# A change to a kernel

A Trainium2 kernel in raw Bass. Each change is traced through the code before it is run; then its result is given, and at the end why.

## The inputs

From the reference program:

~~~python
D_MODEL = 1024
BATCH = 1
SEQ = 512
DEPTH = 2
CHUNK = 64
N_A_LAYERS = DEPTH // 2
N_B_LAYERS = DEPTH - N_A_LAYERS
GMLP_BLOCK = 128
GMLP_WIDTH = D_MODEL
GMLP_GROUPS = 8
GMLP_GROUP_DIM = GMLP_WIDTH // GMLP_GROUPS
ATTN_HEADS = 16
HEAD_DIM = D_MODEL // ATTN_HEADS
LEFT_CHUNKS = 8
BAND_CHUNKS = LEFT_CHUNKS + 1
BAND = BAND_CHUNKS * CHUNK
REL_CLIP = 256
FFN_HIDDEN = 4 * D_MODEL
RMS_EPS = 1e-6
LN_EPS = 1e-5
NEG_INF = -1e30
DEPTH_2 = 1
Q_BLOCK = 128
ROPE_THETA = 10000.0
EPS = 1e-6
GN_EPS = 1e-5
NEG_BIG = -1e30
A_HEADS = 8
A_HEAD_DIM = 64
IDX_HEADS = 8
IDX_DIM = 64
TOPK_MAX = 256
A_WIDTH = A_HEADS * A_HEAD_DIM
R_HEADS = 4
R_QK_DIM = 128
R_V_DIM = 256
R_WIDTH = R_HEADS * R_V_DIM
D_FF = 2816
PLE_DIM = 256
IN_WIDTH = sum(IN_SPLITS)
_drawn_inputs = setup_inputs
def setup_inputs(seed=0):
    out = dict(first_inputs(seed))
    for name, value in second_inputs(seed + 1).items():
        if name != "x":
            out[name + "_2"] = value
    return out
def setup_inputs(seed=0):
    import zlib
    import numpy as np
    out = dict(_drawn_inputs(seed))
    spreads = {}
    factors = {'a_ln_b': 6.324,
     'ffn1_norm_2': 8.0,
     'mix_norm_2': 4.918,
     'ret_gn_2': 8.0,
     'ffn2_norm_2': 8.0,
     'ple_norm_2': 64.0,
     'p_2': 3.166,
     'w_ple_gate_2': 4.689,
     'w_ple_proj_2': 3.167}
    for name, (base, spread) in spreads.items():
        noise = np.random.default_rng([zlib.crc32(name.encode()), seed]).standard_normal(out[name].shape)
        drawn = base * np.exp(spread * noise) if base else spread * noise
        out[name] = __import__('jax').numpy.asarray(drawn.astype(out[name].dtype))
    for name, factor in factors.items():
        out[name] = (out[name] * factor).astype(out[name].dtype)
    return out
~~~

## The kernel

This version passes the check below. Parts that the changes do not touch are left out, as marked.

~~~python
from contextlib import ExitStack, contextmanager
import concourse.bass as bass
from concourse import mybir
F32 = mybir.dt.float32
F32R = mybir.dt.float32r
I32 = mybir.dt.int32
ALU = mybir.AluOpType
ACT = mybir.ActivationFunctionType
AX = mybir.AxisListType.X
P = 128
SEQ = 512
D = 1024
DT = D // P
TT = SEQ // P
SLOTS = 4
# ... lines 16 to 43 left out
    last = groups_of(FFN_B)[-1] * P
# ... lines 45 to 60 left out
    for first, end, zero in WIDE:
# ... lines 62 to 72 left out
class Count:
    def __init__(self, sem, n=0):
        self.sem, self.n, self.terms = sem, n, []
    def now(self, back=0):
        value = self.n - back
        for i, per in self.terms:
            if per:
                value = i * per + value
        return value
    def next(self, k=1):
        self.n += k
        return self.now()
# ... lines 85 to 96 left out
def program(nc, xT, weights, gains, cols, bs, wsT, rel, pos, ident_d, decay, pT, out):
    with ExitStack() as ctx:
# ... lines 99 to 102 left out
        VT = at("VT", 16, [P, TT, D])
# ... lines 104 to 175 left out
        PS = ctx.enter_context(nc.psum_tensor("PS", [P, 8, SEQ], F32))
# ... lines 177 to 182 left out
        evacuated = sem("evacuated")
        pool_go, act_go, dve_go = sem("pool_go"), sem("act_go"), sem("dve_go")
        in_gain, in_const, in_gmlp = sem("in_gain"), sem("in_const"), sem("in_gmlp")
        in_x = [sem(f"in_x{t}") for t in range(DT)]
        in_pos, in_decay, in_p = sem("in_pos"), sem("in_decay"), sem("in_p")
        in_bias = [sem(f"in_bias{a}") for a in range(2)]
        out_written = sem("out_written")
        ones_set = sem("ones_set")
        x_ready = sem("x_parts_ready")
        h_ready = sem("hidden_parts_ready")
        residual = sem("residual_ready")
        sq_ready = sem("squares_ready")
        ss_ready = sem("square_sum_ready")
        xh_ready = sem("high_ready")
        stat_ready = sem("stat_ready")
        root_ready = sem("root_ready")
        ri_ready = sem("rinv_ready")
        spread_ready, ri_copied = sem("rinv_spread"), sem("rinv_copied")
        half_out, half_square = sem("last_tile_half_out"), sem("last_square_half")
        half_spread, half_residual = sem("branch_rinv_half_spread"), sem("residual_half_ready")
        to_act, act_out = sem("to_act"), sem("act_out")
        dve_self, act_self = sem("dve_self"), sem("act_self")
        v_normed, gate_done, gate_read = sem("v_normed"), sem("gate_done"), sem("gate_read")
        ws_masked, rows_done, bias_ready = sem("ws_masked"), sem("ws_row_sums_done"), sem("gate_bias_ready")
        s_done2, x_done, e_done = sem("pair_scores_done"), sem("pair_biased"), sem("pair_exp_done")
        p_done, t_done2, pt_done = sem("pair_probs_ready"), sem("pair_transposed"), sem("pair_probs_t_ready")
        pv_done2, o_high, o_low = sem("pair_values_done"), sem("pair_high_ready"), sem("pair_low_ready")
        avw_done, index_ready = sem("avw_transposed"), sem("index_inputs_ready")
        index_done, relu_done, index_added = sem("index_done"), sem("relu_done"), sem("index_added")
        turned, rotated = sem("rotation_cosine_done"), sem("rotated")
        scores_masked, work_copied = sem("index_scores_masked"), sem("top_work_copied")
        ret_s, ret_p = sem("ret_scores_done"), sem("ret_decayed")
        ret_y, ret_mv, ret_sd = sem("ret_y_done"), sem("ret_variance"), sem("ret_root")
        ret_n, ret_t = sem("ret_normed"), sem("ret_transposed")
        ret_g, ret_c = sem("ret_gate_ready"), sem("ret_gated")
        ret_high, ret_low = sem("ret_high_ready"), sem("ret_low_ready")
        sums_inverted, first_scaled = sem("sparse_sums_inverted"), sem("sparse_first_scaled")
        ya_high, ya_low = sem("sparse_high_ready"), sem("sparse_low_ready")
        ga_ready, gb_ready = sem("merge_gate_a_ready"), sem("merge_gate_b_ready")
        merged, mg_high, mg_low = sem("merged"), sem("merged_high_ready"), sem("merged_low_ready")
        def gain(g, t):
            return GAIN[:, g * DT + t:g * DT + t + 1]
        def col(c):
            return COL[:, c:c + 1]
        def gated_low(g):
            return GL0[:, g, :] if g < 4 else GL1[:, g - 4, :]
        def merge_gate(f):
            return GA0[:, f, :] if f < 4 else GA1[:, f - 4, :]
        def swapped(n):
# ... lines 232 to 237 stand in the diff
            if s < DT * TT - 4:
                return None if s % 2 else FIRST["att_kq"] + SLOTS + s // 2
            return FIRST["att_out"] + 2 + s - (DT * TT - 4)
        def kq_bank(n):
            return 2 + n % 2 + (4 if n < FIRST["att_kq"] + 2 else 0)
        def n_of(t):
            return P * (t + 1)
        def off(t):
            return P * (t * (t + 1) // 2)
        widths = unit_widths()
        def weights_of(u):
            k = weight_slot(u)
            if k < SLOTS:
                return WH[:, k, :], WL[:, k, :]
            high = WLA[:, k - SLOTS, :] if u < 24 else \
                WHB[:, k - SLOTS, :] if 116 <= u < 120 else WH2[:, k - SLOTS, :]
            low = WLB[:, k - SLOTS, :] if 116 <= u < 120 else WLX[k - SLOTS] if 124 <= u < 128 else                 WL2[:, k - SLOTS, :]
            return high, low
        def pool_splits(u):
            return u >= UNITS or any(first <= u < end for first, end in POOL_RANGES)
        block = ctx.enter_context(nc.Block())
        @block.sync
        def _(sp):
            split = Count(weights_split)
            u = column = 0
            for times, widths in weight_plan():
                per = sum(widths)
                def body(i):
                    c = column
                    for s, w in enumerate(widths):
                        slot = (u + s) % SLOTS
                        if u == 0:
                            for t in ((0,), (1, 2), (3, 4), (5, 6))[s]:
                                sp.dma_start(H[:, t, :], xT[:, t, :]).then_inc(in_x[t], 16)
                        sp.wait_ge(weights_split, split.next())
                        src = weights[:, c:c + w] if i is None else weights[:, bass.ds(i * per + c, w)]
                        sp.dma_start(RAW[:, slot, 0:w], src).then_inc(landed[slot], 16)
                        c += w
                    if u == 0:
                        sp.dma_start(H[:, DT - 1, :], xT[:, DT - 1, :]).then_inc(in_x[DT - 1], 16)
                if times == 1:
                    body(None)
                else:
                    with loop(sp, times, [(split, len(widths))]) as i:
                        body(i)
                u += times * len(widths)
                column += times * per
# ... lines 285 to 326 left out
        def _(pe):
            pe.sem_inc(units_done, SLOTS)
            split = Count(weights_split, SLOTS)
            bank = Count(evacuated)
            xr, hr = Count(x_ready), Count(h_ready)
            ss, ri, xp = Count(ss_ready), Count(ri_ready), Count(xh_ready)
            def product(tiles, xh, xl, ready=None, after=None):
                u = split.n - SLOTS
                pe.wait_ge(weights_split, split.next())
                if u in SPARE:
                    bank.next()
                else:
                    pe.wait_ge(evacuated, bank.next())
                for k in range(tiles):
                    if ready is not None:
                        pe.wait_ge(ready.sem, ready.now(back=tiles - 1 - k))
# ... lines 343 to 347 left out
                        after(k)
            def three_passes(bank_, u, w, xh, xl, k, stop):
                high, low = weights_of(u)
                nc.tensor.matmul(PS[:, bank_, :], high[:, w], xh[:, k, :], start=(k == 0), stop=False)
                nc.tensor.matmul(PS[:, bank_, :], high[:, w], xl[:, k, :], start=False, stop=False)
                return nc.tensor.matmul(PS[:, bank_, :], low[:, w], xh[:, k, :], start=False, stop=stop)
            def together(*units, before_last=None, high=None):
                first = split.n - SLOTS
                deepest = max(tiles for tiles, *_ in units)
                for k in range(deepest):
                    if k == deepest - 1 and before_last:
                        before_last()
                    if high:
                        pe.wait_ge(xh_ready, high(k))
                        w = slice(k * P, k * P + P)
                        for s, (tiles, xh, xl, ready) in enumerate(units):
                            if k == 0:
                                pe.wait_ge(weights_split, split.next())
                                pe.wait_ge(evacuated, bank.next())
                            for n, part in enumerate(weights_of(first + s)):
                                nc.tensor.matmul(PS[:, (first + s) % SLOTS, :], part[:, w], xh[:, k, :],
                                                 start=(k == 0 and n == 0), stop=False)
                        pe.wait_ge(ready.sem, ready.now(back=tiles - 1 - k))
                        for s, (tiles, xh, xl, ready) in enumerate(units):
                            last = nc.tensor.matmul(PS[:, (first + s) % SLOTS, :], weights_of(first + s)[0][:, w],
                                                    xl[:, k, :], start=False, stop=(k == tiles - 1))
                            if k == tiles - 1:
                                last.then_inc(units_done, 1)
                        continue
                    for s, (tiles, xh, xl, ready) in enumerate(units):
                        kk = k - (deepest - tiles)
                        if k == 0:
                            pe.wait_ge(weights_split, split.next())
                            pe.wait_ge(evacuated, bank.next())
                        if kk < 0:
                            continue
                        if all(ready is not before for *_, before in units[:s]):
                            pe.wait_ge(ready.sem, ready.now(back=tiles - 1 - kk))
                        w = slice(kk * P, kk * P + P)
                        last = three_passes((first + s) % SLOTS, first + s, w, xh, xl, kk, kk == tiles - 1)
                        if kk == tiles - 1:
                            last.then_inc(units_done, 1)
            def products(xh, xl, ready=None, before_last=None):
                if ready is not None:
                    together(*[(DT, xh, xl, ready)] * 3, before_last=before_last)
                    for s in range(5):
                        product(DT, xh, xl)
                else:
# ... lines 396 to 402 stand in the diff
                    pe.wait_ge(weights_split, split.next())
# ... lines 404 to 417 stand in the diff
            def token_major_half(ready=None, before_last=None, high_now=None):
                first = split.n
                for q in range(4):
                    high, low = weights_of(split.n - SLOTS)
                    pe.wait_ge(weights_split, split.next())
                    if q == 0:
                        pe.wait_ge(evacuated, bank.next(4))
                    for kk in range(2):
                        k = 2 * q + kk
                        if k == DT - 1 and before_last:
                            before_last()
                        w = slice(kk * SEQ, kk * SEQ + SEQ)
                        if high_now:
                            pe.wait_ge(xh_ready, high_now(k))
                        for passes in ((XH, high), (XH, low)), ((XL, high),):
                            if ready is not None and passes[0][0] is XL:
                                pe.wait_ge(ready.sem, ready.now(back=DT - 1 - k))
                            for j in range(TT):
                                tok = slice(j * P, j * P + P)
                                for x, wt in passes:
                                    last = nc.tensor.matmul(PS[:, (first + j) % SLOTS, :], x[:, k, tok], wt[:, w],
                                                            start=(k == 0 and x is XH and wt is high),
                                                            stop=(k == DT - 1 and x is XL))
                    last.then_inc(units_done, 1)
            def products_token_major(ready=None, before_last=None, high_now=None):
                if ready is not None:
                    token_major_half(ready, before_last, high_now)
                    spread(5)
                    token_major_half()
                else:
                    with loop(pe, 2, [(split, 4), (bank, 4)]):
                        token_major_half()
            def stat():
                pe.wait_ge(ss_ready, ss.next(DT))
                for j in range(TT):
                    last = nc.tensor.matmul(PS[:, 6, j:j + 1], SS[:, j * P:j * P + P], ONES[:, 0:1],
                                            start=True, stop=True)
                last.then_inc(stat_ready, 1)
            def spread(bank_):
                pe.wait_ge(ri_ready, ri.next())
                for j in range(TT):
                    last = nc.tensor.matmul(PS[:, bank_, j * P:j * P + P],
                                            RT[:, TT + j:TT + j + 1].to_broadcast([P, P]), IDENT[:],
                                            start=True, stop=True)
                last.then_inc(spread_ready, 1)
            def keep_busy(times, src):
                for k in range(times if src is not None else 0):
                    nc.tensor.matmul(PS[:, 7, :], src[:, 0, 0:P], src[:, k % 2, :], start=True, stop=True)
            branches = Count(half_square)
            def branch_stat():
# ... lines 468 to 473 left out
                for j in range(TT):
                    if j == 0:
                        pe.wait_ge(half_square, halves)
                    if j == 2:
                        pe.wait_ge(sq_ready, ss.now())
# ... lines 479 to 492 left out
            def ffn(tiles, gated):
                sizes = groups_of(tiles)
                ups = 2 if gated else 1
                def group(size, first=False):
                    if first:
                        together(*[(DT, XH, XL, xr)] * SLOTS, before_last=stat, high=lambda k: xp.now() + k + 1)
# ... lines 499 to 507 left out
                with loop(pe, len(sizes) - 2, [(split, per), (bank, per), (hr, DT)]):
                    group(DT)
                group(sizes[-1])
            def first_half():
                for k in range(DT):
# ... lines 513 to 518 left out
                    for x, wt in (XH, high), (XL, high), (XH, low):
                        if x is XL:
                            pe.wait_ge(x_ready, k + 1)
                        if wt is low:
                            pe.wait_ge(weights_split, q + 1 + SLOTS)
                        for j in range(TT):
                            last = nc.tensor.matmul(PS[:, j, :], x[:, k, j * P:j * P + P], wt[:, w],
                                                    start=(k == 0 and x is XH and wt is high),
                                                    stop=(k == DT - 1 and wt is low))
                    if k % 2 == 1:
                        last.then_inc(units_done, 1)
            def second_half():
                for q in range(4):
# ... lines 532 to 534 left out
                    for j in range(TT):
                        if q == 0 and j == 2:
                            pe.wait_ge(root_ready, 1)
                        for kk in range(2):
                            k = 2 * q + kk
                            w = slice(kk * SEQ, kk * SEQ + SEQ)
                            for x, wt in (XH, high), (XH, low), (XL, high):
                                last = nc.tensor.matmul(PS[:, 4 + j, :], x[:, k, j * P:j * P + P], wt[:, w],
                                                        start=(k == 0 and x is XH and wt is high),
# ... lines 544 to 554 left out
            def row_sums():
                pe.wait_ge(ws_masked, 1)
                pe.wait_ge(evacuated, TT + 2 + SLOTS)
                for half in range(2):
                    last = nc.tensor.matmul(PS[:, 4 + half, :], ONES[:],
                                            WST[:, half * 4:half * 4 + 4, :].rearrange("p g i -> p (g i)"),
                                            start=True, stop=True)
                last.then_inc(rows_done, 1)
            def spatial(g):
# ... lines 564 to 568 left out
                for n in range(TT):
                    last = nc.tensor.matmul(PS[:, 4 + g % 4, n * P:n * P + P], VT[:, n, g * P:g * P + P],
# ... lines 571 to 604 left out
            split.n, bank.n, xr.n = FIRST["ffn_a0"] + SLOTS, FIRST["ffn_a0"], 2 * DT
# ... lines 606 to 612 left out
            token_major_half(xr, stat, lambda k: xp.now() + k + 1)
            spread(5)
            half_by_banks()
# ... lines 616 to 674 left out
            def pair_values(s):
# ... lines 676 to 679 left out
                for k in range(t + 1):
                    for hh in range(2):
                        last = nc.tensor.matmul(PS[hh * HD:hh * HD + HD, p % 2, t * P:t * P + P],
                                                VT[:, k, (2 * p + hh) * HD:(2 * p + hh) * HD + HD],
# ... lines 684 to 704 left out
                out_low(n, DT - 1).then_inc(units_done, 1)
            split.n, bank.n = out0 + 3 + SLOTS, out0 + 3
            for n in range(out0 + 3, out0 + DT):
                pe.wait_ge(weights_split, split.next())
                pe.wait_ge(evacuated, bank.next())
                for k in range(DT):
                    out_high(n, k)
                    last = out_low(n, k)
                last.then_inc(units_done, 1)
            stat_and_spread(OH)
            xp.n = 5 * DT
            xr.next(DT)
            ffn(FFN_A, False)
            stat_and_spread(HH)
            xp.n = 6 * DT
            xr.next(DT)
            ffn(FFN_B, True)
            xr.next(DT)
            xp.n = 7 * DT
            together(*[(DT, XH, XL, xr)] * 3, before_last=stat, high=lambda k: xp.now() + k + 1)
            spread(5)
            for s in range(3):
                product(DT, XH, XL)
            avw = FIRST["mix_heads"] + 5
            def transpose_avw():
                pe.wait_ge(evacuated, avw + 1 + SLOTS)
                for j in range(TT):
                    last = nc.tensor.transpose(PS[:, 7, j * P:j * P + P], T[:, 2, j * P:j * P + P], IDENT[:])
                last.then_inc(avw_done, 1)
            def index_pair(m):
                t, a = divmod(m, PAIRS)
                if m == 0:
                    pe.wait_ge(rotated, 5)
                if m == 1:
                    pe.wait_ge(index_ready, 1)
                if m >= 2:
                    pe.wait_ge(relu_done, 2 * m - 2)
                for hh in range(2):
                    r = slice(hh * HD, hh * HD + HD)
                    nc.tensor.matmul(PS[:, 4 + m % 2 * 2 + hh, 0:n_of(t)], AQIQ[r, 4 + a, t * P:t * P + P],
                                     IK[r, 0:n_of(t)], start=True, stop=True).then_inc(index_done, 1)
            def beside_heads(j):
                if j == 3:
                    transpose_avw()
                if j % 2 == 1 and 0 <= j // 2 - 1 < TT * PAIRS:
                    index_pair(j // 2 - 1)
            for s in range(5):
# ... lines 752 to 759 stand in the diff
                    pe.wait_ge(weights_split, u + 1 + SLOTS)
                    pe.wait_ge(evacuated, evacuations + SLOTS)
                last = three_passes(2 + u % 2, u, slice(k * P, k * P + P), XH, XL, k, k == DT - 1)
                if k == DT - 1:
                    last.then_inc(units_done, 1)
            def ret_gate(n):
                for k in range(DT):
                    two_bank_tile(rg0 + n, k, rg0 - 3 if n == 0 else rg0 + n - 1)
            def ret_scores(h):
                pe.wait_ge(rotated, 12 + 2 * h)
                if h:
# ... lines 771 to 776 stand in the diff
                                     R1[:, 2 * h, k * P:SEQ], start=True, stop=True).then_inc(ret_s, 1)
            def ret_values(h):
                if h:
                    pe.wait_ge(ret_low, 2 * h)
                else:
                    pe.wait_ge(evacuated, rg0 - 1 + SLOTS)
                for t in range(TT):
                    pe.wait_ge(ret_p, TT * h + t + 1)
                    for k in range(t + 1):
                        last = nc.tensor.matmul(PS[:, t // 2, t % 2 * 256:t % 2 * 256 + 256],
                                                T[:, k, (t - k) * P:(t - k + 1) * P],
                                                VT[:, k, h * 256:h * 256 + 256], start=(k == 0), stop=(k == t))
                    last.then_inc(ret_y, 1)
            def ret_transposes(h):
                for c in range(2):
                    for t in range(TT):
                        if c == 0:
                            pe.wait_ge(ret_n, TT * h + t + 1)
                        last = nc.tensor.transpose(PS[:, ret_bank(c), t * P:t * P + P],
                                                   YN[:, t, c * P:c * P + P], IDENT[:])
                    last.then_inc(ret_t, 1)
            ret_scores(0)
            for h in range(4):
                ret_gate(2 * h)
                ret_values(h)
                ret_gate(2 * h + 1)
                if h < 3:
                    ret_scores(h + 1)
                ret_transposes(h)
            first_step, last_step = DT * TT, DT * TT + PAIRS * TT
            def sparse_scores(s):
                p, t = divmod(s - first_step, TT)
                if s == first_step:
                    pe.wait_ge(ret_p, 4 * TT)
                pe.wait_ge(x_done, 2 * s)
                for hh in range(2):
                    r = slice(hh * HD, hh * HD + HD)
                    nc.tensor.matmul(PS[:, 4 + hh, 0:n_of(t)], AQIQ[r, p, t * P:t * P + P],
                                     AK[r, 0:n_of(t)], start=True, stop=True).then_inc(s_done2, 1)
            def sparse_transposes(s):
                t = (s - first_step) % TT
                if s == first_step:
                    pe.wait_ge(ret_low, DT)
                for hh in range(2):
                    if hh == 0:
                        pe.wait_ge(first_scaled, s - first_step + 1)
                    else:
                        pe.wait_ge(p_done, first_step + s + 1)
# ... lines 825 to 855 left out
            def branch_b_product():
                u = split.n - SLOTS
                pe.wait_ge(weights_split, split.next())
                pe.wait_ge(evacuated, bank.next())
# ... lines 860 to 867 left out
            split.n, bank.n = FIRST["merge"] + SLOTS, FIRST["merge"]
# ... lines 869 to 890 left out
        def _(act):
# ... lines 892 to 910 left out
            def last_square(src, ready):
                act.wait_ge(ss_ready, sq.now(back=1))
# ... lines 913 to 918 left out
            def square(src):
                if sq.n >= 2:
                    act.wait_ge(ss_ready, sq.now(back=1))
# ... lines 922 to 948 left out
            def copy_rinv(bank=5):
                act.wait_ge(spread_ready, sp_.next())
                S.activation(RI[:], PS[:, bank, :], ACT.Copy).then_inc(ri_copied, 1)
# ... lines 952 to 1005 left out
            def gelu_values(half):
                act.wait_ge(units_done, (half + 1) * SLOTS + SLOTS)
                for j in range(TT):
                    S.activation(VT[:, j, half * SEQ:half * SEQ + SEQ], PS[:, half * 4 + j, :],
# ... lines 1010 to 1030 left out
            for j in range(TT):
                S.activation(VT[:, j, :], VT[:, j, :], ACT.Identity, bias=NMX[:, j:j + 1],
# ... lines 1033 to 1066 left out
            def load_bias(p):
                h = slice(2 * p, 2 * p + 2)
                to = slice(p % 2 * 2, p % 2 * 2 + 2)
                act.dma_start(BIAS[CH:P, to, :], rel[CH:P, h, :]).then_inc(in_bias[p % 2], 16)
                act.dma_start(BIAS[0:CH, to, 0:SEQ - CH], rel[0:CH, h, 0:SEQ - CH]).then_inc(in_bias[p % 2], 16)
# ... lines 1072 to 1123 left out
            def swap_halves(n, u, half):
                act.wait_ge(turned, n + 1)
                if n >= 2:
                    act.wait_ge(rotated, n - 1)
                src = PS[:, u % SLOTS, :]
                for b in range(0, P, half):
                    o = b + half if b // half % 2 == 0 else b - half
                    last = S.activation(swapped(n)[o:o + half, :], src[b:b + half, :], ACT.Copy)
# ... lines 1132 to 1135 left out
            def relus(first, last):
                for n in range(first, last):
# ... lines 1138 to 1141 left out
                    S.activation(RELU[:, n % 4, 0:n_of(t)], PS[:, 4 + n % 4, 0:n_of(t)], ACT.Relu)\
                     .then_inc(relu_done, 1)
# ... lines 1144 to 1154 left out
            act.wait_ge(rotated, 18)
            act.dma_start(DECAY[:], decay).then_inc(in_decay, 16)
            rg0, ga0 = FIRST["ret_gate"], FIRST["merge_a"]
            def ret_silu(n):
                act.wait_ge(evacuated, rg0 + n + 1 + SLOTS)
# ... lines 1160 to 1247 left out
        def _(dve):
# ... lines 1249 to 1260 left out
            def unit(shift=0):
                bank = bank_of(done.n - SLOTS + shift)
                dve.wait_ge(units_done, done.next())
                return PS[:, bank, :]
# ... lines 1265 to 1274 left out
            def add_square(first):
                if not first:
                    dve.wait_ge(ss_ready, ss.now())
# ... lines 1278 to 1300 left out
            def branch_rinv():
                dve.wait_ge(root_ready, rr.now() + 1)
# ... lines 1303 to 1310 left out
            def post_and_pre(g_out, gs, m, end):
                branch_rinv()
                for n, half in enumerate(HALVES):
                    dve.wait_ge(half_spread, spreads.next())
                    z = T[:, 2, half]
                    link(V.tensor_tensor(z, m[:, 0, half], PS[:, 4 + n, 0:SEQ // 2], ALU.mult))
                    V.scalar_tensor_tensor(H[:, 0, half], z, gain(g_out, 0), H[:, 0, half], ALU.mult, ALU.add)\
                     .then_inc((half_residual, residual)[n], 1)
                for t in range(1, DT + 1):
# ... lines 1320 to 1327 left out
                    if t < DT:
                        dve.wait_ge(dve_self, me.now())
# ... lines 1330 to 1351 left out
            def ffn(first, tiles, gated, tail, tables=False):
# ... lines 1353 to 1365 left out
                def gated_units(u, n, turn):
                    for s in range(n):
# ... lines 1368 to 1372 left out
                        dve.wait_ge(evacuated, done.now())
# ... lines 1374 to 1421 left out
            def half_step(u, gs):
                for t in range(DT + 1):
# ... lines 1424 to 1429 left out
                    if t < DT:
                        dve.wait_ge(evacuated, done.now())
# ... lines 1432 to 1446 left out
            def value_stats(half):
                for j in range(TT):
                    dve.wait_ge(evacuated, half * TT + j + 1 + SLOTS)
                    V.bn_stats(BN[:, j, half, :], VT[:, j, half * SEQ:half * SEQ + SEQ]).then_inc(dve_self, 1)
# ... lines 1451 to 1457 left out
            for j in range(TT):
                dve.wait_ge(dve_self, me.now(back=TT - 1 - j))
# ... lines 1460 to 1469 left out
                for g in range(DT):
                    V.scalar_tensor_tensor(BS[:, g, :], PS[:, 4 + g // 4, g % 4 * P:g % 4 * P + P], col(C_LNB + g),
                                           BS[:, g, :], ALU.mult, ALU.add).then_inc(bias_ready, 1)
            def gate(g):
                dve.wait_ge(gate_done, g + 1)
                if g == 0:
                    dve.wait_ge(bias_ready, DT)
                if g >= 2:
                    dve.wait_ge(to_act, 2 + g - 1)
                t = T[:, 2 + g % 2, :]
                V.scalar_tensor_tensor(t.rearrange("p (n i) -> p n i", i=P),
                                       PS[:, 4 + g % 4, :].rearrange("p (n i) -> p n i", i=P), col(C_LNG + g),
                                       BS[:, g:g + 1, :].to_broadcast([P, TT, P]), ALU.mult, ALU.add)\
                 .then_inc(gate_read, 1)
                dve.wait_ge(act_out, 2 + g)
                dve.wait_ge(gate_read, g + 1)
                V.tensor_tensor(R1[:, g, :], t, R1[:, g, :], ALU.mult).then_inc(to_act, 1)
            def gated_low_part(g):
                dve.wait_ge(xh_ready, xh.next())
                V.tensor_tensor(gated_low(g), R1[:, g, :], GH[:, g, :].bitcast(F32), ALU.subtract)\
                 .then_inc(x_ready, 1)
            for f in range(DT):
                if f >= 2:
                    dve.wait_ge(act_out, f)
                V.tensor_tensor(T[:, f % 2, :], unit(), RI[:], ALU.mult).then_inc(evacuated, 1)
                if f == 0:
                    gate_bias()
                for g in ((), (), (), (0, 1, 2), (3,), (4,), (5,), (6,))[f]:
                    gate(g)
                if f == 6:
                    for g in range(3):
                        gated_low_part(g)
                if f < 7:
                    for u in ((12, 13), (14, 15), (16, 17), (18,), (19,), (20,), (21,))[f]:
                        split_low(u)
            gated_low_part(3)
            gate(7)
            for g in range(4, DT):
                if g == DT - 1:
                    split_low(22)
                gated_low_part(g)
            split_low(23)
            ao.n = 1 + DT
            branch(FIRST["gmlp_out"], False, m=M0)
            post_and_pre(G_MIX0_OUT, x_parts(G_FFN0), M0, FIRST["ffn_a0"])
            rinv()
            ffn(FIRST["ffn_a0"], FFN_A, False, lambda u: branch(u, True))
# ... lines 1517 to 1535 stand in the diff
                dve.wait_ge(units_done, done.next())
                V.tensor_tensor(KQ[:, p % 2, :], PS[:, kq_bank(kq0 + 2 * p), :], RI[:], ALU.mult).then_inc(evacuated, 1)
            def take_q(p):
                dve.wait_ge(units_done, done.next())
                V.scalar_tensor_tensor(KQ[:, 2 + p % 2, :], PS[:, kq_bank(kq0 + 2 * p + 1), :], HD ** -0.5, RI[:], ALU.mult, ALU.mult)\
                 .then_inc(evacuated, 1)
            def low_output(p):
                dve.wait_ge(o_high, p + 1)
                t = slice(p * P, p * P + P)
                V.tensor_tensor(OL[:, :, t], PS[:, p % 2, :].rearrange("p (t n) -> p t n", t=TT),
                                OH[:, p, :].rearrange("p (t n) -> p t n", t=TT).bitcast(F32), ALU.subtract)\
                 .then_inc(o_low, 1)
            take_k(0)
            take_q(0)
            for s in range(DT * TT):
                p, t = divmod(s, TT)
                n = n_of(t)
                if t == 0:
                    dve.wait_ge(in_bias[p % 2], 32 * (p // 2 + 1))
                for hh in range(2):
                    c = s % 2 * 2 + hh
                    dve.wait_ge(s_done2, 2 * s + hh + 1)
                    if s >= 2:
                        dve.wait_ge(t_done2, 2 * s - 3 + hh)
                    V.tensor_tensor_reduce(PROB[:, s % 2, hh, 0:n], PS[:, 4 + hh, 0:n],
                                           BIAS[:, p % 2 * 2 + hh, SEQ - n:SEQ],
                                           -1.0, 3e38, ALU.add, ALU.min, NMX[:, c:c + 1]).then_inc(x_done, 1)
                if t == 1 and p < DT - 1:
                    take_k(p + 1)
                if t == 3 and p < DT - 1:
                    take_q(p + 1)
                if t == 1 and p:
                    low_output(p - 1)
                for hh in range(2):
                    c = s % 2 * 2 + hh
                    x = PROB[:, s % 2, hh, 0:n]
                    dve.wait_ge(e_done, 2 * s + hh + 1)
                    link(V.reciprocal(RECX[:, c:c + 1], SUMX[:, c:c + 1]))
                    V.tensor_scalar(x, x, RECX[:, c:c + 1], None, ALU.mult).then_inc(p_done, 1)
                if ahead_of(s) is not None:
                    split_low(ahead_of(s))
            low_output(DT - 1)
            for v in (6, 7):
                split_low(out0 + v)
            branch(FIRST["att_out"], False, m=M2, shift=2)
            post_and_pre(G_MIX1_OUT, x_parts(G_FFN1), M2, FIRST["ffn_a1"])
            rinv()
# ... lines 1583 to 1592 left out
            def cosine_part(n, cos, scale):
                if n >= 2:
                    dve.wait_ge(rotated, n - 1)
                V.scalar_tensor_tensor(T[:, n % 2 * 2, :], unit(), scale, cos, ALU.mult, ALU.mult).then_inc(turned, 1)
            def sine_part(n, dst, sin, scale):
# ... lines 1598 to 1600 left out
                V.tensor_tensor(dst, swapped(n), T[:, n % 2 * 2, :], ALU.add).then_inc(rotated, 1)
# ... lines 1602 to 1607 left out
            dve.wait_ge(dve_self, me.next(2))
            sine_part(4, IK[:], SIN64, 1.0)
            dve.wait_ge(rotated, 4)
            V.tensor_tensor(T[:, 2, :], unit(), RI[:], ALU.mult).then_inc(evacuated, 1)
            dve.wait_ge(avw_done, 1)
            link(V.tensor_copy(AVW[:].rearrange("p t n -> p (t n)"), PS[:, 7, :]))
            V.tensor_scalar(AVW[:, :, HD:HD + 8], AVW[:, :, HD:HD + 8], 8 ** -0.5, None, ALU.mult)\
             .then_inc(index_ready, 1)
            dve.wait_ge(index_ready, 1)
            def index_adds(t, first, last):
                s = SC[:, off(t):off(t) + n_of(t)]
                for h in range(first, last):
                    n = 8 * t + h
                    w = AVW[:, t, HD + h:HD + h + 1]
                    dve.wait_ge(relu_done, n + 1)
                    if h == 0:
                        V.tensor_scalar(s, RELU[:, n % 4, 0:n_of(t)], w, None, ALU.mult).then_inc(index_added, 1)
                    else:
                        dve.wait_ge(index_added, n)
                        V.scalar_tensor_tensor(s, RELU[:, n % 4, 0:n_of(t)], w, s, ALU.mult, ALU.add)\
                         .then_inc(index_added, 1)
                if last == 8:
                    dve.wait_ge(index_added, 8 * t + 8)
                    V.memset(s[0:CH, n_of(t) - CH:n_of(t)], NEG).then_inc(scores_masked, 1)
            def take(first, rounds):
                for r in range(first, first + rounds):
                    t = 1 + r // 16
                    if r % 16 == 0:
                        dve.wait_ge(work_copied, t)
                    work = MK[:, off(t):off(t) + n_of(t)]
                    link(V.max(TOP[:], work))
                    link(V.match_replace(work, TOP[:], work, TAKEN))
            index_adds(0, 0, 8)
            for t in range(TT):
                cosine_part(5 + t, COS64, HD ** -0.5)
                if t < TT - 1:
                    index_adds(t + 1, 0, 4)
                else:
                    take(0, 2)
                sine_part(5 + t, AQIQ[:, t, :], SIN64, HD ** -0.5)
                if t < TT - 1:
                    index_adds(t + 1, 4, 8)
            cosine_part(9, COS64, 1.0)
            take(2, 2)
            sine_part(9, AK[:], SIN64, 1.0)
            for n in range(8):
                scale = 1.0 if n % 2 == 0 else P ** -0.5
                cosine_part(10 + n, COS128, scale)
# ... lines 1656 to 1664 stand in the diff
                link(V.tensor_scalar(ok, ok, 0.5 * NEG, None, ALU.is_gt))
                if t:
                    link(V.scalar_tensor_tensor(ok, MK[:, c], 0.5 * TAKEN, ok, ALU.is_lt, ALU.mult))
                V.tensor_scalar(MK[:, c], ok, -NEG, NEG, ALU.mult, ALU.add).then_inc(dve_self, 1)
                me.next()
            rg0, ga0 = FIRST["ret_gate"], FIRST["merge_a"]
            dve.wait_ge(in_decay, 16)
            def ret_decay(h):
                for k in range(TT):
                    n, at_ = SEQ - k * P, 256 if k == 3 else 0
                    dve.wait_ge(ret_s, TT * h + (k + 1 if k < 2 else TT))
                    V.tensor_tensor(T[:, k, 0:n], PS[:, 4 + min(k, 2), at_:at_ + n], DECAY[:, h, 0:n],
                                    ALU.mult).then_inc(ret_p, 1)
            def two_bank_unit(u, dst):
                dve.wait_ge(units_done, done.next())
                assert done.n == u + 1 + SLOTS
                V.tensor_tensor(dst, PS[:, 2 + u % 2, :], RI[:], ALU.mult).then_inc(evacuated, 1)
            def ret_norm(h):
                y = [PS[:, t // 2, t % 2 * 256:t % 2 * 256 + 256] for t in range(TT)]
                for t in range(TT):
                    if t % 2 == 0:
                        dve.wait_ge(ret_y, TT * h + t + 2)
                    V.bn_stats(BN[:, t, 0, :], y[t]).then_inc(dve_self, 1)
                    me.next()
                for t in range(TT):
                    dve.wait_ge(dve_self, me.now(back=TT - 1 - t))
                    last = V.bn_aggr(MV[:, t, :], BN[:, t, 0, :])
                last.then_inc(ret_mv, 1)
                dve.wait_ge(ret_sd, h + 1)
                link(V.reciprocal(RSD[:], SD[:]))
                for t in range(TT):
                    V.tensor_scalar(YN[:, t, :], y[t], MV[:, t, 0:1], RSD[:, t:t + 1],
                                    ALU.subtract, ALU.mult).then_inc(ret_n, 1)
            def ret_gated(h):
                for c in range(2):
                    f = 2 * h + c
                    y = PS[:, ret_bank(c), :]
                    dve.wait_ge(ret_t, f + 1)
                    dve.wait_ge(ret_g, f + 1)
                    V.tensor_tensor(y, y, GT[:, f % 4, :], ALU.mult).then_inc(ret_c, 1)
                for c in range(2):
                    f = 2 * h + c
                    dve.wait_ge(ret_c, f + 1)
                    dve.wait_ge(ret_high, f + 1)
                    V.scalar_tensor_tensor(RL[:, :, f * P:f * P + P],
                                           PS[:, ret_bank(c), :].rearrange("p (t n) -> p t n", t=TT), gain(G_RET, f),
                                           RH[:, f, :].rearrange("p (t n) -> p t n", t=TT).bitcast(F32),
                                           ALU.mult, ALU.subtract).then_inc(ret_low, 1)
            ret_decay(0)
            for h in range(4):
                two_bank_unit(rg0 + 2 * h, GT[:, 2 * h % 4, :])
# ... lines 1716 to 1719 left out
                two_bank_unit(rg0 + 2 * h + 1, GT[:, (2 * h + 1) % 4, :])
# ... lines 1721 to 1723 left out
            dve.wait_ge(dve_self, me.now())
# ... lines 1725 to 1755 left out
            for f in range(DT):
# ... lines 1757 to 1766 left out
                dve.wait_ge(evacuated, done.now())
# ... lines 1768 to 1787 left out
            for t in range(DT):
# ... lines 1789 to 1792 left out
                dve.wait_ge(evacuated, done.now())
# ... lines 1794 to 1806 left out
def lay_out(i):
# ... lines 1808 to 1819 left out
    def token_major(w):
        for half in range(2):
            for q in range(4):
                unit(w[q * 2 * P:(q + 1) * 2 * P, half * SEQ:half * SEQ + SEQ])
# ... lines 1824 to 1831 left out
        first = 0
# ... lines 1833 to 1839 left out
    token_major(w_in[:, D:])
# ... lines 1841 to 1843 left out
    token_major(i["w_v"])
# ... lines 1845 to 1864 left out
    token_major(rv)
# ... lines 1866 to 1885 left out
    for half, inv, sign in ((32, C_INV64, C_SIGN64), (64, C_INV128, C_SIGN128)):
        freq = np.power(f32(10000.0), -np.arange(half, dtype=f32) / f32(half))
        cols[:, inv] = np.tile(freq, P // half)
        cols[:, sign] = np.where(np.arange(P) % (2 * half) < half, -1.0, 1.0)
# ... lines 1890 to 1919 left out
~~~

## The check

Each version is built for the chip and then run in the instruction-level simulator with its race detector on. The run must end, and the outputs must be finite and agree with the reference within bounds. A version can fail by a data race, a semaphore race, a deadlock, NaN or inf, wrong values, a read of memory that it has not written, or a refusal by the build. The simulator fills memory that was never written with NaN and refuses most reads of bytes that still belong to an earlier tile.

## Change 1, to the kernel above

~~~diff
--- before.py
+++ after.py
@@ -232,6 +232,8 @@
             if n < 5:
                 return PS[:, 4 + n % 2 * 2, :]
             return T[:, n % 2 * 2 + 1, :] if n < 10 else PS[:, 4 + n % 2, :]
+        def value_bank(j):
+            return (6, 7, 4, 5)[j]
         def ret_bank(c):
             return (7, 1)[c]
         def ahead_of(s):
@@ -396,7 +398,7 @@
                     with loop(pe, 2, [(split, 4), (bank, 4)]):
                         for s in range(4):
                             product(DT, xh, xl)
-            def half_by_banks():
+            def half_by_banks(half=None):
                 first = split.n
                 for q in range(4):
                     high, low = weights_of(split.n - SLOTS)
@@ -404,14 +406,20 @@
                     if q == 0:
                         bank.next(4)
                     for j in range(TT):
-                        if q == 0:
-                            pe.wait_ge(evacuated, bank.now(back=TT - 1 - j))
+                        if q == 0 and half == 0:
+                            if j == 0:
+                                pe.wait_ge(relu_done, 8 * TT)
+                            if j >= 2:
+                                pe.wait_ge(rotated, 15 + j)
+                        if q == 0 and half != 0:
+                            pe.wait_ge(evacuated, bank.now(back=(2 if half == 1 else 1) * TT - 1 - j))
                         tok = slice(j * P, j * P + P)
                         for kk in range(2):
                             k = 2 * q + kk
                             w = slice(kk * SEQ, kk * SEQ + SEQ)
                             for x, wt in (XH, high), (XH, low), (XL, high):
-                                last = nc.tensor.matmul(PS[:, (first + j) % SLOTS, :], x[:, k, tok], wt[:, w],
+                                to = value_bank(j) if half == 0 else (first + j) % SLOTS
+                                last = nc.tensor.matmul(PS[:, to, :], x[:, k, tok], wt[:, w],
                                                         start=(k == 0 and x is XH and wt is high),
                                                         stop=(k == DT - 1 and x is XL))
                     last.then_inc(units_done, 1)
@@ -752,8 +760,8 @@
                 product(DT, XH, XL, after=lambda k: beside_heads(s * DT + k))
             for s in range(8):
                 product(DT, XH, XL)
-            half_by_banks()
-            half_by_banks()
+            half_by_banks(0)
+            half_by_banks(1)
             rg0, ga0 = FIRST["ret_gate"], FIRST["merge_a"]
             def two_bank_tile(u, k, evacuations):
                 if k == 0:
@@ -771,6 +779,7 @@
                     pe.wait_ge(ret_p, TT * h)
                 else:
                     pe.wait_ge(rotated, 18)
+                    pe.wait_ge(evacuated, rg0 - TT + SLOTS)
                 for k in range(TT):
                     at_ = 256 if k == 3 else 0
                     nc.tensor.matmul(PS[:, 4 + min(k, 2), at_:at_ + SEQ - k * P], R1[:, 2 * h + 1, k * P:k * P + P],
@@ -1517,19 +1526,20 @@
             post_and_pre(G_FFN0_OUT, x_parts(G_KV), M, FIRST["att_v"])
             recip()
             sp_.next()
-            def token_major(half, to):
+            def token_major(half, upper=False):
                 first = done.n
                 dve.wait_ge(units_done, done.next(4))
                 for j in range(TT):
-                    V.tensor_scalar(VT[:, j, half * SEQ:half * SEQ + SEQ], PS[:, (first + j) % SLOTS, :],
+                    src = value_bank(j) if upper else (first + j) % SLOTS
+                    V.tensor_scalar(VT[:, j, half * SEQ:half * SEQ + SEQ], PS[:, src, :],
                                     RT[:, 4 + j:5 + j], None, ALU.mult).then_inc(evacuated, 1)
-            token_major(0, VT)
+            token_major(0)
             dve.wait_ge(ri_copied, rc.next())
             for t in range(DT):
                 low_part(t, G_MIX1, HH, HL, h_ready)
                 if t % 2 == 1:
                     split_low(FIRST["att_v"] + DT + t // 2)
-            token_major(1, VT)
+            token_major(1)
             link(V.memset(BIAS[0:CH, :, SEQ - CH:SEQ], NEG))
             kq0, out0 = FIRST["att_kq"], FIRST["att_out"]
             def take_k(p):
@@ -1656,9 +1666,9 @@
                 take(4 + 2 * n, 2)
                 sine_part(10 + n, R1[:, n, :], SIN128, scale)
             take(20, 12)
-            token_major(0, VT)
+            token_major(0, upper=True)
             take(32, 9)
-            token_major(1, VT)
+            token_major(1)
             def mask(t):
                 c = slice(off(t), off(t) + n_of(t))
                 ok = SC[:, c]
~~~

### Trace

1. Hunks in order.
 - `value_bank(j)` is added and gives PSUM banks 6, 7, 4, 5.
 - `half_by_banks` takes `half`. For `half == 0` the wait on `evacuated` becomes waits on `relu_done` and `rotated`, and the target becomes `value_bank(j)`. For `half == 1` the `back` argument grows by TT.
 - The two retention value calls pass 0 and 1.
 - `ret_scores(0)` gains `pe.wait_ge(evacuated, rg0 - TT + SLOTS)`.
 - The DVE `token_major` drops `to` and gains `upper`, which picks its source bank. Its two attention calls and its two retention calls are rewritten.

2. Names and other callers. `value_bank` sits beside `ret_bank`, ahead of the engine functions, so both PE and DVE can see it. `half_by_banks()` is still called bare for the attention values. There `half` is None, so `half != 0` holds and `back` is `1 * TT - 1 - j`, the old value, with the old bank. All four printed DVE calls match the new signature. The `token_major(w)` in `lay_out` is a separate function.

3. Unit numbers.
 - From the printed structure: 8 value units, 8 gate units and 8 gmlp_out units make `ffn_a0` start at 24. This agrees with `u < 24` in `weights_of`.
 - FFN_A, if it is 4096/128 = 32 tiles, takes 32 up and 32 down units, to 88.
 - Attention takes 8 + 16 + 8, to 120. The second FFN_A runs to 184.
 - FFN_B with 22 tiles takes 44 + 24, to 252.
 - Heads are 3 + 3 + 5 + 8 = 19 units, 252 to 270. Value half 0 is 271 to 274, half 1 is 275 to 278, and rg0 = 279.
 - Cross-check: `ret_gate(0)` uses bank 2 + 279 % 2 = 3, and half 1 tile 0 sits in bank 275 % 4 = 3, which `rg0 - 3` guards. The numbering fits.

4. Meaning of the counter. Elsewhere `evacuated >= u + 1 + SLOTS` means that unit u has been read out, and a producer of unit u waits for `u + 1`, so that u − 4 is out.

5. Do banks 6 and 7 come free for half 0, tiles 0 and 1? Their last users are the index pairs. With m = 15, `4 + m % 2 * 2 + hh` gives 6 and 7. The readers are `PS[:, 4 + n % 4, ...]` in `relus`, each incrementing `relu_done` once. Index heads number 8 per t and TT is 4, so 32 increments exist, and `8 * TT` is 32. Every relu has then completed, which frees tile 0 and tile 1 under one wait at j = 0. The DVE read of bank 7 for AVW precedes `index_ready`, which PE waits for at m = 1. `swapped(n)` uses bank 6 only for n = 1 and 3, and `rotated >= 5` precedes m = 0.

6. Do banks 4 and 5 come free for tiles 2 and 3? Late rotations use `PS[:, 4 + n % 2, :]`: n = 16 uses bank 4 and n = 17 uses bank 5. `sine_part` reads the bank in its final add with `.then_inc(rotated, 1)`, so n = 16 finishing makes 17 and n = 17 makes 18. The wait `15 + j` gives 17 at j = 2 and 18 at j = 3. Bank 4 may be written while n = 17 still uses bank 5. These are separate banks, and the Trainium skill's page on PSUM says that different banks do not collide.

7. Can these waits lock? Before half 0, PE has issued all 19 head units and all 16 index pairs: `beside_heads` goes to j = 39, which covers m = 15 at j = 33. So relu 32 and rotation 18 need nothing later from PE. DVE performs all index adds, takes and rotations before it waits for half 0's units. No cycle appears. Later q trips wait only for weights, as before.

8. Half 1. After `bank.next(4)` the count is 279, so `back = 7 - j` yields 272 + j. This is unit 267 + j evacuated, the previous occupant of bank (275 + j) % 4: banks 3, 0, 1, 2 for units 267, 268, 269, 270. Half 0 no longer uses those banks, so its evacuation is not required. The middle case j = 1 waits for 273, which is unit 268 in bank 0, as needed. DVE's cosine read of the same bank is ahead of the ACT swap through `turned`. The increment for these units is in left-out lines of `sine_part`; the old half 0 wait depended on the same values, 272 to 275.

9. Could a DVE increment from half 0 stand in for a late increment of a rotation unit? DVE reaches half 0 only after all 18 sine parts, whose waits are partly left out. PE itself has waited for `rotated >= 18`, which follows each final swap read of a rotation unit. The cover is therefore present even apart from the counter.

10. DVE side. At `token_major(0, upper=True)`, `done.next(4)` reaches 278, so all four half 0 units are done. It reads 6, 7, 4, 5 in tile order, matching PE. `token_major(1)` uses `done.n` = 279 − 1 = 278 on entry, giving banks (278 + j) % 4 = 2, 3, 0, 1, against PE's `first`. Is that a mismatch?

11. Correction to step 10. `done` carries SLOTS, so before half 0 it is 275, and `next(4)` makes 279. On entry to half 1 `first` = 279, giving banks 3, 0, 1, 2. PE's `first` is `split.n` = 279 as well. They agree, and the units_done wait becomes 283.

12. `ret_scores(0)` writes banks 4, 5, 6, which now hold half 0 values. The new wait is 279 − 4 + 4 = 279, which by step 4 is unit 274 evacuated, the last tile of half 0. DVE increments in tile order, so tiles in 6, 7, 4, 5 are all read. DVE gets there without retention scores. Bank 7 is next written in `ret_transposes(0)`, after `ret_n`, far behind that read on DVE.

13. `ret_gate(0)` waits 279 − 3 + 4 = 280: unit 275, bank 3, correct. `ret_gate(1)` waits for 283 and writes bank 2, the last tile's. `ret_values(0)` uses banks 0 and 1, tiles j = 1 and 2, and waits 282, unit 277: correct, with `ret_p` also behind the second `token_major`.

14. Does running further ahead break anything else? PE can now finish half 1 before DVE empties half 0, so `units_done` rises earlier and weight slots free earlier. Once split, the slots are read only by those matmuls. Whether extra slots such as WH2 or WL2 alias selection buffers at these units depends on left-out layout lines, so this stays open. VT is still written by DVE in the old order.

15. Accumulation. Each tile now has its own bank, and `start` at k = 0 with XH and high clears only that tile's bank, as the skill's PSUM page states. Groups interleaved across q stay in separate banks. A tile is [128, 512] fp32, one full bank, and DVE reads one PSUM tensor per `tensor_scalar`, which is legal.

16. Weighing. Every printed bank hand-over is covered with exact counts, and no wait depends on its own consumer. The riskiest new access is half 0's write into bank 5, closed by `pe.wait_ge(rotated, 15 + j)`; next is `ret_scores(0)` over the same banks, closed by the added `evacuated` wait. The remaining risk is an ordering in left-out code that leaned on half 1 following half 0's evacuation. The forecast is that the version passes.

Verdict before the run: it passes the check (chance of passing: 88 in 100).

### Result

The version passed the check. It also gave the right result on a Trainium2 chip.

## Why change 1 passed

A near version failed with a data race:

~~~text
PsumBankConflict: PSUM bank conflict (core 0): PE WRITE(PS) and the earlier Activation WRITE(PS) both use PSUM bank 4, partitions 0-31, and nothing orders them: the earlier instruction is Activation instruction #869 and engine PE is only synchronized with Activation instructions through #863.
Prior Instruction I-13801 : ACT Activation out=[dt.float32@PS_set+2048:[[4096, 64], [1, 512]]] in=[dt.float32@PS_set+262656:[[4096, 64], [1, 512]], 0, 1, 0] func=ActivationFunctionType.Copy  update:S[act_out]++1
[cut]
~~~

From that version to this one:

~~~diff
--- before.py
+++ after.py
@@ -233,4 +233,6 @@
                 return PS[:, 4 + n % 2 * 2, :]
             return T[:, n % 2 * 2 + 1, :] if n < 10 else PS[:, 4 + n % 2, :]
+        def value_bank(j):
+            return (6, 7, 4, 5)[j]
         def ret_bank(c):
             return (7, 1)[c]
@@ -405,6 +407,9 @@
                         bank.next(4)
                     for j in range(TT):
-                        if q == 0 and half == 0 and j == 0:
-                            pe.wait_ge(relu_done, 8 * TT)
+                        if q == 0 and half == 0:
+                            if j == 0:
+                                pe.wait_ge(relu_done, 8 * TT)
+                            if j >= 2:
+                                pe.wait_ge(rotated, 15 + j)
                         if q == 0 and half != 0:
                             pe.wait_ge(evacuated, bank.now(back=(2 if half == 1 else 1) * TT - 1 - j))
@@ -414,5 +419,5 @@
                             w = slice(kk * SEQ, kk * SEQ + SEQ)
                             for x, wt in (XH, high), (XH, low), (XL, high):
-                                to = 4 + j if half == 0 else (first + j) % SLOTS
+                                to = value_bank(j) if half == 0 else (first + j) % SLOTS
                                 last = nc.tensor.matmul(PS[:, to, :], x[:, k, tok], wt[:, w],
                                                         start=(k == 0 and x is XH and wt is high),
@@ -1526,5 +1531,5 @@
                 dve.wait_ge(units_done, done.next(4))
                 for j in range(TT):
-                    src = 4 + j if upper else (first + j) % SLOTS
+                    src = value_bank(j) if upper else (first + j) % SLOTS
                     V.tensor_scalar(VT[:, j, half * SEQ:half * SEQ + SEQ], PS[:, src, :],
                                     RT[:, 4 + j:5 + j], None, ALU.mult).then_inc(evacuated, 1)
~~~

The easiest place to break is value half 0's move into banks 4 and 5, which ACT's late rotation swaps also write: `swapped(n)` returns `PS[:, 4 + n % 2, :]` from n = 10 on. What keeps it right is `pe.wait_ge(rotated, 15 + j)`: 17 before bank 4, 18 before bank 5. In `sine_part`, the add that increments `rotated` reads `swapped(n)`, so 17 means n = 16 has been read from bank 4 and 18 means n = 17 has been read from bank 5.

The near version had only `pe.wait_ge(relu_done, 8 * TT)` and sent tile 0 to `4 + j`, bank 4. The relu count closes the index pairs' use of the banks but not the later swaps. The message names a PE write and an ACT Copy write in bank 4. The Copy's output offset 2048 is bank 4, partition 0; its input offset 262656 is bank 1, partition 64. That is the second 64-partition copy of a swap, likely n = 16, whose unit 269 sits in bank 269 % 4 = 1.

`value_bank` puts tiles 0 and 1 in banks 6 and 7, which the relu wait does free. The deciding rule, that engines sharing a bank and quadrant must be ordered, comes from the message and from the Trainium skill's page on PSUM.

The trace in hindsight. Step 6 decided it, with step 5 for banks 6 and 7; the near run confirms that the hazard those waits cover is real, in bank 4. Step 7 is false in "DVE performs all index adds, takes and rotations before it waits for half 0's units": only 32 of the 48 take rounds precede it, since `take(32, 9)` and later takes follow `token_major(0, upper=True)`. No cycle arises from that. Step 10's "(278 + j) % 4 = 2, 3, 0, 1" is false: `done.n` is 279, giving 3, 0, 1, 2, as step 11 corrected. Steps 8 and 9 leaned on left-out increments and waits of `swap_halves` and `sine_part`, step 14 on a left-out layout; the pass found no fault there under this check.

To carry over. When a PSUM tile is moved to other banks, list each bank's last user on every engine, and check that the new writer waits on a count reached only after that user's final read, not just on the count of one earlier user.
